# A change to a kernel

A Trainium2 kernel in Tile. Each change is traced through the code before it is run; then its result is given, and at the end why.

## The inputs

From the reference program:

~~~python
D_MODEL = 1024
BATCH = 1
SEQ = 512
DEPTH = 2
HEAD_DIM = 64
NSA_HEADS = 8
NSA_KV_GROUPS = 2
NSA_HPG = NSA_HEADS // NSA_KV_GROUPS
CMP_LEN = 32
CMP_STRIDE = 16
CMP_HIDDEN = 256
SEL_BLOCK = 64
SEL_TOPK = 16
WINDOW = 512
NSA_QBLOCK = 64
FORCE_BONUS = 1e4
GLA_HEADS = 4
GLA_DK = 32
GLA_DV = 64
GLA_RANK = 16
GLA_TAU = 16.0
GLA_CHUNK = 64
SG_GROUPS = 4
SG_CH = 64
SG_CHUNK = 128
NSA_W = NSA_HEADS * HEAD_DIM
GLA_W = GLA_HEADS * GLA_DV
SG_W = SG_GROUPS * SG_CH
D_MIX = NSA_W + GLA_W + SG_W
KV_W = NSA_KV_GROUPS * HEAD_DIM
IN_SIZES = (NSA_W, KV_W, KV_W, KV_W, KV_W, KV_W, KV_W, NSA_HEADS * 3,
            GLA_HEADS * GLA_DK, GLA_HEADS * GLA_DK, GLA_W, GLA_RANK, GLA_W, 2 * SG_W)
D_IN = sum(IN_SIZES)
D_FF = -(-8 * D_MODEL // (3 * 256)) * 256
ROPE_THETA = 10000.0
NORM_EPS = 1e-6
kernel_name = "hybrid_nsa_gla_gmlp_trunk"
_drawn_inputs = setup_inputs
def setup_inputs(seed: int = 0) -> dict:
    key = jax.random.key(seed)
    ks = jax.random.split(key, 32)
    L = DEPTH
    res = (2.0 * DEPTH) ** -0.5
    def nrm(k, shape, scale):
        return jax.random.normal(k, shape, jnp.float32) * scale
    def gain(k, shape):
        return 1.0 + nrm(k, shape, 0.02)
    return {
        "x": nrm(ks[0], (BATCH, SEQ, D_MODEL), 1.0),
        "attn_norm": gain(ks[1], (L, D_MODEL)),
        "w_in": nrm(ks[2], (L, D_MODEL, D_IN), D_MODEL ** -0.5),
        "cmp_pos_k": nrm(ks[3], (L, CMP_LEN, HEAD_DIM), 0.1),
        "cmp_w1_k": nrm(ks[4], (L, CMP_LEN * HEAD_DIM, CMP_HIDDEN), (CMP_LEN * HEAD_DIM) ** -0.5),
        "cmp_w2_k": nrm(ks[5], (L, CMP_HIDDEN, HEAD_DIM), CMP_HIDDEN ** -0.5),
        "cmp_pos_v": nrm(ks[6], (L, CMP_LEN, HEAD_DIM), 0.1),
        "cmp_w1_v": nrm(ks[7], (L, CMP_LEN * HEAD_DIM, CMP_HIDDEN), (CMP_LEN * HEAD_DIM) ** -0.5),
        "cmp_w2_v": nrm(ks[8], (L, CMP_HIDDEN, HEAD_DIM), CMP_HIDDEN ** -0.5),
        "gla_w_up": nrm(ks[9], (L, GLA_RANK, GLA_HEADS * GLA_DK), GLA_RANK ** -0.5),
        "gla_b_up": nrm(ks[10], (L, GLA_HEADS * GLA_DK), 0.1),
        "gla_norm": gain(ks[11], (L, GLA_DV)),
        "sg_ln_g": gain(ks[12], (L, SG_W)),
        "sg_ln_b": nrm(ks[13], (L, SG_W), 0.02),
        "sg_w": nrm(ks[14], (L, SG_GROUPS, SG_CHUNK, SG_CHUNK), SG_CHUNK ** -0.5),
        "sg_b": 1.0 + nrm(ks[15], (L, SG_GROUPS, SG_CHUNK), 0.1),
        "w_out": nrm(ks[16], (L, D_MIX, D_MODEL), D_MIX ** -0.5 * res),
        "ffn_norm": gain(ks[17], (L, D_MODEL)),
        "w_gate": nrm(ks[18], (L, D_MODEL, D_FF), D_MODEL ** -0.5),
        "w_up": nrm(ks[19], (L, D_MODEL, D_FF), D_MODEL ** -0.5),
        "w_down": nrm(ks[20], (L, D_FF, D_MODEL), D_FF ** -0.5 * res),
        "final_norm": gain(ks[21], (D_MODEL,)),
    }
def setup_inputs(seed=0):
    import zlib
    import numpy as np
    out = dict(_drawn_inputs(seed))
    spreads = {}
    factors = {'attn_norm': 4.717,
     'cmp_pos_k': 8.0,
     'cmp_pos_v': 12.782,
     'gla_b_up': 5.962,
     'gla_norm': 8.0,
     'sg_ln_g': 8.0,
     'sg_ln_b': 8.0,
     'ffn_norm': 4.949,
     'final_norm': 7.546}
    for name, (base, spread) in spreads.items():
        noise = np.random.default_rng([zlib.crc32(name.encode()), seed]).standard_normal(out[name].shape)
        drawn = base * np.exp(spread * noise) if base else spread * noise
        out[name] = __import__('jax').numpy.asarray(drawn.astype(out[name].dtype))
    for name, factor in factors.items():
        out[name] = (out[name] * factor).astype(out[name].dtype)
    return out
~~~

## The kernel

This version passes the check below. Parts that the changes do not touch are left out, as marked.

~~~python
import math
from contextlib import ExitStack
import numpy as np
import concourse.bass as bass
import concourse.tile as tile
from concourse import mybir
from concourse._compat import with_exitstack
F32 = mybir.dt.float32
F32R = mybir.dt.float32r
BF16 = mybir.dt.bfloat16
I32 = mybir.dt.int32
U8 = mybir.dt.uint8
AF = mybir.ActivationFunctionType
ALU = mybir.AluOpType
AX = mybir.AxisListType
P = 128
SEQ = 512
D = 1024
L = 2
KT = D // P
NT = SEQ // P
DFF = 2816
NF = DFF // P
H = 8
G = 2
HD = 64
NC_ = 31
GH = 4
DK = 32
# ... lines 30 to 40 stand in the diff
        ang = (pos.astype(np.float32)[:, None] * inv[None, :]).astype(np.float32).astype(np.float64)
        c, s = np.cos(ang), np.sin(ang)
        return np.concatenate([c, c, -s, s], axis=1).astype(np.float32)
    tok = rope_tab(np.arange(SEQ)).reshape(NT, P, 2, HD).transpose(1, 2, 0, 3)
    rope = np.ascontiguousarray(tok).reshape(P, 2 * NT * HD)
    cend = np.arange(NC_) * 16 + 31
    ct = rope_tab(np.concatenate([cend, cend]))
    ropec = np.zeros((P, 2 * HD), np.float32)
    ropec[: 2 * NC_] = ct
# ... lines 50 to 56 stand in the diff
            m = b + s
            if t >= m:
                tsel[m : t + 1, l, t] = 1
            else:
# ... lines 61 to 70 stand in the diff
    for n in range(NT):
# ... lines 72 to 87 stand in the diff
def trunk_kernel(ctx: ExitStack, tc: tile.TileContext, a, out, tap=None):
    nc = tc.nc
    sq_d = 1.0 / D
    cp = ctx.enter_context(tc.tile_pool(name="cp", bufs=1))
    wp = ctx.enter_context(tc.tile_pool(name="wp", bufs=1))
    kp = ctx.enter_context(tc.tile_pool(name="kp", bufs=1))
# ... lines 94 to 96 left out
    def nm(s):
        uid[0] += 1
        return f"{s}_{uid[0]}"
    PB = {"g": 2, "s": 3, "t": 2, "o": 1}
    def psum(tag):
# ... lines 102 to 113 stand in the diff
    o += NT * HD
    cosc = cf[:, o : o + HD]
    sinc = cf[:, o + HD : o + 2 * HD]
    o += 2 * HD
    bdm = cf[:, o : o + GH * DV]
    o += GH * DV
    triu = cf[:, o : o + P]
    o += P
    hones = cf[:, o : o + GH]
# ... lines 123 to 138 stand in the diff
    q.dma_start(raw0[32:40, 0:P], a["final_norm"].rearrange("(m p) -> m p", p=P))
    q.dma_start(raw0[40:48, 0:P], a["sg_b"].rearrange("l g p -> (l g) p"))
    for w_i, nmv in enumerate(("cmp_pos_k", "cmp_pos_v")):
        src = a[nmv].rearrange("l (b r) d -> (l b) r d", r=2)
# ... lines 143 to 151 left out
    def g_attn(l):
        return vec[:, 8 * l : 8 * l + 8]
    def g_ffn(l):
        return vec[:, 16 + 8 * l : 24 + 8 * l]
# ... lines 156 to 162 left out
    xT = cp.tile([P, KT, SEQ], F32, name="xT")
    def dbg(name, ap):
        if tap is not None and name in tap:
            nc.sync.dma_start(tap[name], ap)
    def rsqrt(dst, v, n):
        half_v = small(n, "nv", 2)
        nc.vector.tensor_scalar(half_v, v, -0.5, None, op0=ALU.mult)
        ib = small(n, "ni", 2, I32)
        nc.vector.tensor_scalar(ib, v.bitcast(I32), 1, None, op0=ALU.logical_shift_right)
        nc.vector.tensor_scalar(ib, ib, -1, 0x5F3759DF, op0=ALU.mult, op1=ALU.add)
        y = ib.bitcast(F32)
        t = small(n, "nt", 2)
        for it in range(3):
            nc.vector.tensor_tensor(t, y, y, op=ALU.mult)
            nc.vector.tensor_tensor(t, t, half_v, op=ALU.mult)
            d = dst if it == 2 else y
            nc.vector.scalar_tensor_tensor(d, t, 1.5, y, op0=ALU.add, op1=ALU.mult)
    def kt_tile():
        return kp.tile([P, 2, 2, SEQ], F32R, tag="kt", name=nm("kt"), bufs=6)
    def split_scaled(kt, kk, src, gcol):
        nc.scalar.activation(kt[:, kk, 0, :], src, AF.Copy, scale=gcol)
        nc.vector.scalar_tensor_tensor(kt[:, kk, 1, :], src, gcol, kt[:, kk, 0, :].bitcast(F32),
                                       op0=ALU.mult, op1=ALU.subtract)
    def split_psum(hi, lo, src):
        nc.scalar.copy(hi, src)
        nc.vector.tensor_tensor(lo, src, hi.bitcast(F32), op=ALU.subtract)
    def w_unit(n, loads):
# ... lines 190 to 197 stand in the diff
            nc.sync.dma_start(raw[:, 0 : nk * w].rearrange("p (k c) -> p k c", k=nk),
                              mat[r0 : r0 + nk * P, c0 : c0 + w].rearrange("(k p) c -> p k c", p=P))
        hl = w_unit(nk * w, loads)
        return hl[:, :, 0 : nk * w].rearrange("p s (k c) -> p s k c", k=nk)
    def mm3(ps, lh, ll, rh, rl, start, stop):
        nc.tensor.matmul(ps, lh, rh, start=start, stop=False)
        nc.tensor.matmul(ps, lh, rl, start=False, stop=False)
        nc.tensor.matmul(ps, ll, rh, start=False, stop=stop)
    class Norm:
        def __init__(self):
            self.acc = sm.tile([P, SEQ], F32, tag="nacc", name=nm("nacc"), bufs=1)
            self.n = 0
        def add(self, src):
            if self.n == 0:
                nc.scalar.activation(self.acc, src, AF.Square)
            else:
                s = sm.tile([P, SEQ], F32, tag="nsq", name=nm("nsq"), bufs=1)
                nc.scalar.activation(s, src, AF.Square)
                nc.gpsimd.tensor_tensor(self.acc, self.acc, s, op=ALU.add)
            self.n += 1
        def finish(self):
            ps = psum("t")
            for t in range(NT):
                nc.tensor.matmul(ps[:, t : t + 1], self.acc[:, t * P : (t + 1) * P], ones1, start=True, stop=True)
            v = small(NT, "nvar", 2)
            nc.vector.tensor_scalar(v, ps[:, 0:NT], sq_d, EPS, op0=ALU.mult, op1=ALU.add)
            self.r = small(NT, "rstd", 2)
            rsqrt(self.r, v, NT)
            return self.r
        def broadcast(self):
            ps = psum("t")
            for t in range(NT):
                nc.tensor.matmul(ps[:, t * P : (t + 1) * P], self.r[:, t : t + 1].to_broadcast([P, P]), ident,
                                 start=True, stop=True)
# ... lines 232 to 254 stand in the diff
            nrm.add(xT[:, m, :])
            if kts is not None:
                split_scaled(kts[m // 2], m % 2, xT[:, m, :], gcols[:, m : m + 1])
    def o_transposed(src, kt):
        for kk in range(2):
# ... lines 260 to 263 left out
    def mixer(l, norm, xkt):
        w_in = a["w_in"][l]
        rstd = norm.finish()
        rb = norm.broadcast()
        rh = small(NT, "rh", 2)
        nc.vector.tensor_scalar(rh, rstd, 0.5, None, op0=ALU.mult)
        rq = small(NT, "rq", 2)
        nc.vector.tensor_scalar(rq, rstd, 0.125, None, op0=ALU.mult)
# ... lines 272 to 276 left out
        def proj_tok(units, width, evac):
            ks = [(u, k0, kk) for u, k0, nk in units for kk in range(nk)]
            for t in range(NT):
                ps = psum("g")
                for n, (u, k0, kk) in enumerate(ks):
# ... lines 282 to 288 stand in the diff
            for k in range(KT):
                for b in range(2):
# ... lines 291 to 297 stand in the diff
                us.append((w_rows(w_in, k0 * P, nk, c0, w), k0, nk))
                k0 += nk
            return us
        with tc.tile_pool(name=f"mx{l}", bufs=1) as mp:
            def tmp(n=SEQ, dt=F32):
                return mp.tile([P, SEQ], dt, tag="tmp", name=nm("tmp"), bufs=6)[:, 0:n]
            vst = mp.tile([P, NT, 2, G, 2, HD], F32R, name=nm("vst"))
            kcst = mp.tile([P, 2, G, 32], F32R, name=nm("kcst"))
# ... lines 306 to 316 stand in the diff
                wps = psum("t")
                for g in range(4):
                    nc.tensor.transpose(wps[:, g * P : (g + 1) * P], wraw[:, g * P : (g + 1) * P], ident)
# ... lines 320 to 359 left out
                for w_i, nmw in enumerate("kv"):
                    blk = ap.tile([P, 16, G, NC_], F32, tag="blk", name=nm("blk"), bufs=1)
                    for g in range(G):
                        for lp in range(2):
                            base = kvT[w_i][g * 64 : (g + 1) * 64, :]
                            src = bass.AP(tensor=base.tensor, offset=base.offset + lp,
                                          ap=[list(base.ap[0]), [2, 16], [16, NC_]])
# ... lines 367 to 383 stand in the diff
                    nc.scalar.dma_start(w2, a["cmp_w2_" + nmw][l].rearrange("(k p) d -> p k d", p=P))
                    tp = psum("t")
                    for kk in range(2):
# ... lines 387 to 393 stand in the diff
                            nc.tensor.matmul(cps[0:62, 0:HD], hT[:, kk, :], w2[:, kk, :], start=kk == 0, stop=kk == 1)
                        c1 = tmp(HD)[0:62]
                        c2 = tmp(HD)[0:62]
# ... lines 397 to 410 left out
                    else:
# ... lines 412 to 420 left out
                        for g in range(G):
# ... lines 422 to 426 left out
                            for h in range(GH):
                                r = slice(32 * h, 32 * h + 32)
                                nc.scalar.copy(vcb[r, g, h, 0, :], cps[r, 0:HD])
                                nc.vector.tensor_tensor(vcb[r, g, h, 1, :], cps[r, 0:HD], vcb[r, g, h, 0, :].bitcast(F32),
                                                        op=ALU.subtract)
# ... lines 432 to 444 stand in the diff
                    rc = rstd[:, t : t + 1]
                    nc.scalar.activation(gates[:, t, :], ps[:, 0:24], AF.Tanh, scale=rh[:, t : t + 1])
                    nc.scalar.activation(gv[:, t, :], ps[:, 24:280], AF.Copy, scale=rc)
# ... lines 448 to 485 left out
                def ev_gr(t, ps):
# ... lines 487 to 489 left out
                    nc.scalar.activation(rs, ps[:, 0:256], AF.Copy, scale=rh[:, t : t + 1])
                    nc.vector.scalar_tensor_tensor(sr[:, t, :], th, 1.0, rs, op0=ALU.add, op1=ALU.mult)
                    nc.gpsimd.tensor_tensor(sr[:, t, :].rearrange("p (h d) -> p h d", h=GH),
# ... lines 493 to 499 stand in the diff
                qk = tmp()
                nc.gpsimd.tensor_tensor(qk, qkT[0], qkT[1], op=ALU.mult)
                dps = psum("s")
                for t in range(NT):
# ... lines 504 to 510 stand in the diff
                ats = []
                for n in range(2):
                    at_ = gp.tile([P, GH, P], F32, name=nm("at"))
                    nc.gpsimd.memset(at_, 0.0)
# ... lines 515 to 540 stand in the diff
                    for lv, s in enumerate(LEVELS):
                        nb = 64 // s
                        ps = psum("t")[:, 0:256]
# ... lines 544 to 556 left out
                    if t < NT - 1:
# ... lines 558 to 563 left out
                        if t == 0:
                            nc.vector.tensor_tensor(sbd, sps, bdm, op=ALU.mult)
                        else:
# ... lines 567 to 573 stand in the diff
                nc.vector.tensor_reduce(oss, osq, axis=AX.X, op=ALU.add)
                nc.vector.tensor_scalar(oss, oss, 1.0 / DV, EPS, op0=ALU.mult, op1=ALU.add)
                orr = small(16, "orr", 1)
# ... lines 577 to 582 left out
            def ev_b(t, ps):
# ... lines 584 to 592 left out
                for b in range(2):
                    k3 = p4[:, b, 0, :].rearrange("p (g d) -> p g d", g=2)
                    a1 = t1[:, b * P : (b + 1) * P].rearrange("p (g d) -> p g d", g=2)
                    a2 = t2[:, b * P : (b + 1) * P].rearrange("p (g d) -> p g d", g=2)
                    nc.vector.scalar_tensor_tensor(a1, k3, rc, cosb[:, t, :].unsqueeze(1).to_broadcast([P, 2, 64]),
                                                   op0=ALU.mult, op1=ALU.mult)
                    nc.vector.scalar_tensor_tensor(a2[:, :, 0:32], k3[:, :, 32:64], rc,
                                                   sinb[:, t, 0:32].unsqueeze(1).to_broadcast([P, 2, 32]),
                                                   op0=ALU.mult, op1=ALU.mult)
# ... lines 602 to 646 stand in the diff
                    for hh in range(2):
                        hs = slice(64 * hh, 64 * hh + 64)
                        ls = slice(64 - 64 * hh, 128 - 64 * hh)
# ... lines 650 to 657 stand in the diff
                            c = cs[:, i * P + h4 * 32 : i * P + (h4 + 1) * 32]
                            qs = qst[g][:, h4, i * P : (i + 1) * P]
                            nc.tensor.matmul(c, qs, kcst[:, 0, g, :], start=True, stop=False, skip_group_check=True)
# ... lines 661 to 663 left out
                    nmx = small(16, "cnm", 2)
# ... lines 665 to 677 left out
                    nc.vector.tensor_tensor(pc3, pc3, cd.unsqueeze(2).to_broadcast([P, 16, 32]), op=ALU.mult)
                    ps = psum("t")
                    for i in range(NT):
# ... lines 681 to 749 stand in the diff
        with tc.tile_pool(name=f"ff{l}", bufs=1) as fp:
            for f0, nf in ((0, 8), (8, 8), (16, 6)):
                acts = []
# ... lines 753 to 774 left out
                for m in range(KT):
                    u = w_rows(a["w_down"][l], f0 * P, nf, m * P, P)
                    ps = psum("t")
                    for k in range(nf):
                        mm3(ps, u[:, 0, k, :], u[:, 1, k, :], acts[k][:, 0, :], acts[k][:, 1, :], k == 0, k == nf - 1)
                    residual_out(m, ps, g_next, kts_next, nrm_next if last else None)
    for l in range(L):
# ... lines 782 to 788 stand in the diff
            xkt = [kt_tile() for _ in range(4)]
            ffn(l, fnorm, fkt, xkt, norm, g_attn(l + 1))
        else:
            ffn(l, fnorm, fkt, None, norm, None)
        dbg(f"xb{l}", xT)
    with tc.tile_pool(name="fin", bufs=1) as fp:
        rstd = norm.finish()
# ... lines 796 to 799 left out
                t_ = fp.tile([P, SEQ], F32, tag="xg", name=nm("xg"), bufs=8)
# ... lines 801 to 828 left out
~~~

## The check

Each version is built for the chip and then run in the instruction-level simulator with its race detector on. The run must end, and the outputs must be finite and agree with the reference within bounds. A version can fail by a data race, a semaphore race, a deadlock, NaN or inf, wrong values, a read of memory that it has not written, or a refusal by the build. The simulator fills memory that was never written with NaN and refuses most reads of bytes that still belong to an earlier tile. Tile gives a tile its slot at its first write; tiles of one tag take their slots in the order in which the code first writes them, while other ready work may be reordered; a deadlock over slots is found when the kernel is built.

## Change 1, to the kernel above

~~~diff
--- before.py
+++ after.py
@@ -30,11 +30,13 @@
 DV = 64
 EPS = 1e-6
 NEG = -1e30
+WPRI = 400
+EPRI = 600
+JS = 2
 LEVELS = (64, 32, 16, 8, 4, 2, 1)
 C_Q, C_KC, C_VC, C_KS, C_GT, C_GQ, C_GV, C_GA, C_GR, C_UV = (
     0, 512, 640, 768, 1280, 1304, 1560, 1816, 1832, 2088)
 def shape_constants():
-    import ml_dtypes
     half = HD // 2
     inv = (1.0 / (np.float32(10000.0) ** (np.arange(half, dtype=np.float32) / np.float32(half)))).astype(np.float32)
     def rope_tab(pos):
@@ -50,7 +52,7 @@
     j = np.arange(P)
     i = np.arange(P)
     tsel = np.zeros((P, 9, P), np.float32)
-    lmask = np.zeros((P, 7, 64), np.uint8)
+    lmask = np.zeros((P, 7, 64), np.float32)
     for l, s in enumerate(LEVELS):
         for t in range(P):
             b = t // (2 * s) * (2 * s)
@@ -61,10 +63,10 @@
                 tsel[t + 1 : m, l, t] = 1
         up = np.array([b * 2 * s + s + r for b in range(P // (2 * s)) for r in range(s)])
         ub = up // (2 * s)
-        lmask[:, l, :] = ((j[:, None] // (2 * s) == ub[None, :]) & (j[:, None] % (2 * s) < s)).astype(np.uint8)
+        lmask[:, l, :] = ((j[:, None] // (2 * s) == ub[None, :]) & (j[:, None] % (2 * s) < s)).astype(np.float32)
     tsel[:, 7, :] = j[:, None] > i[None, :]
     tsel[:, 8, :] = j[:, None] <= i[None, :]
-    eye8 = np.eye(P, dtype=np.uint8)
+    eye8 = np.eye(P, dtype=np.float32)
     masks8 = np.concatenate([lmask.reshape(P, 448), eye8], axis=1)
     t = np.arange(SEQ).reshape(NT, P)
     cm = np.zeros((P, NT, 32), np.float32)
@@ -72,16 +74,16 @@
         bad = (np.concatenate([cend, [10 ** 6]])[None, :] > t[n][:, None])
         cm[:, n, :] = np.where(bad, NEG, 0.0)
     dm = np.where(i[None, :] > j[:, None], NEG, 0.0)
-    mb = np.concatenate([np.eye(P), dm, cm.reshape(P, -1)], axis=1).astype(ml_dtypes.bfloat16)
+    mb = np.concatenate([np.eye(P), dm, cm.reshape(P, -1)], axis=1).astype(np.float32)
     hb = np.zeros((P, GH, DV), np.float32)
     hones = np.zeros((P, GH), np.float32)
     for h in range(GH):
         hb[h * DK : (h + 1) * DK, h] = 1
         hones[h * DK : (h + 1) * DK, h] = 1
     triu = (j[:, None] <= i[None, :]).astype(np.float32)
-    cf = np.concatenate([np.eye(P, dtype=np.float32), rope, ropec, hb.reshape(P, -1), triu, hones,
+    cf = np.concatenate([rope, ropec, hb.reshape(P, -1), triu, hones,
                          np.ones((P, 1), np.float32)], axis=1).astype(np.float32)
-    return {"cf": cf, "tsel": tsel.reshape(P, -1), "m8": masks8, "mb": mb}
+    return {"eye": np.eye(P, dtype=np.float32), "cf": cf, "tsel": tsel.reshape(P, -1), "cm": np.concatenate([masks8, mb], axis=1).astype(np.float32)}
 class K:
     pass
 @with_exitstack
@@ -102,12 +104,11 @@
         return pp.tile([P, 512], F32, tag=tag, name=nm("ps" + tag), bufs=PB[tag])
     def small(n, tag, bufs=4, dt=F32):
         return sm.tile([P, n], dt, tag=tag, name=nm(tag), bufs=bufs)
+    ident = cp.tile([P, P], F32, name="ident")
+    nc.sync.dma_start(ident, a["eye"])
     ncf = a["cf"].shape[1]
     cf = cp.tile([P, ncf], F32, name="cf")
-    nc.sync.dma_start(cf, a["cf"])
     o = 0
-    ident = cf[:, 0:P]
-    o = P
     cosb = cf[:, o : o + NT * HD].rearrange("p (t d) -> p t d", t=NT)
     o += NT * HD
     sinb = cf[:, o : o + NT * HD].rearrange("p (t d) -> p t d", t=NT)
@@ -123,16 +124,20 @@
     o += GH
     ones1 = cf[:, o : o + 1]
     mb = cp.tile([P, 2 * P + NT * 32], BF16, name="mb")
-    nc.scalar.dma_start(mb, a["mb"])
     identb = mb[:, 0:P]
     dmask = mb[:, P : 2 * P]
     cmask = mb[:, 2 * P :].rearrange("p (t c) -> p t c", t=NT)
     m8 = cp.tile([P, 448 + P], U8, name="m8")
-    nc.scalar.dma_start(m8, a["m8"])
+    def load_constants():
+        nc.sync.dma_start(cf, a["cf"])
+        cmr = wp.tile([P, 1024], F32, tag="raw", name="cmr", bufs=3)
+        nc.sync.dma_start(cmr[:, 0 : 448 + 3 * P + NT * 32], a["cm"])
+        nc.gpsimd.tensor_copy(mb, cmr[:, 448 + P : 448 + 3 * P + NT * 32])
+        nc.gpsimd.tensor_copy(m8, cmr[:, 0 : 448 + P])
     lmask = m8[:, 0:448].rearrange("p (l i) -> p l i", l=7)
     eye8 = m8[:, 448:]
-    raw0 = wp.tile([P, 1024], F32, tag="raw", name="vec_raw", bufs=3)
-    nc.vector.memset(raw0[:, 0:256], 0.0)
+    raw0 = wp.tile([P, 2, 1024], F32, tag="hl", name="vec_raw", bufs=4)[:, 0, 0 : 2 * P]
+    nc.vector.memset(raw0, 0.0)
     q = nc.scalar
     q.dma_start(raw0[0:16, 0:P], a["attn_norm"].rearrange("l (m p) -> (l m) p", p=P))
     q.dma_start(raw0[16:32, 0:P], a["ffn_norm"].rearrange("l (m p) -> (l m) p", p=P))
@@ -190,8 +195,9 @@
         raw = wp.tile([P, 1024], F32, tag="raw", name=nm("raw"), bufs=3)
         loads(raw)
         hl = wp.tile([P, 2, 1024], F32R, tag="hl", name=nm("hl"), bufs=4)
-        nc.scalar.copy(hl[:, 0, 0:n], raw[:, 0:n])
-        nc.vector.tensor_tensor(hl[:, 1, 0:n], raw[:, 0:n], hl[:, 0, 0:n].bitcast(F32), op=ALU.subtract)
+        with tc.high_priority(offset=WPRI):
+            nc.scalar.copy(hl[:, 0, 0:n], raw[:, 0:n])
+            nc.vector.tensor_tensor(hl[:, 1, 0:n], raw[:, 0:n], hl[:, 0, 0:n].bitcast(F32), op=ALU.subtract)
         return hl
     def w_rows(mat, r0, nk, c0, w):
         def loads(raw):
@@ -232,23 +238,37 @@
             rb = sm.tile([P, SEQ], F32, tag="rb", name=nm("rb"), bufs=1)
             nc.scalar.copy(rb, ps)
             return rb
-    norm = Norm()
+    class TokNorm(Norm):
+        def finish(self):
+            v = small(NT, "nvar", 2)
+            nc.vector.tensor_scalar(v, self.ssq, sq_d, EPS, op0=ALU.mult, op1=ALU.add)
+            self.r = small(NT, "rstd", 2)
+            rsqrt(self.r, v, NT)
+            return self.r
+    norm = TokNorm()
+    norm.ssq = small(NT, "xssq", 1)
     xkt = [kt_tile() for _ in range(4)]
-    xraw = []
-    for t in range(NT):
-        if t < 3:
-            r = wp.tile([P, 1024], F32, tag="raw", name=nm("raw"), bufs=3)
-        else:
-            r = wp.tile([P, 2, 1024], F32, tag="hl", name=nm("hl"), bufs=4)[:, 0, :]
-        nc.sync.dma_start(r, a["x"][0, t * P : (t + 1) * P, :])
-        xraw.append(r)
-    for m in range(KT):
-        ps = psum("s")
+    with tc.tile_pool(name="x0", bufs=1) as xp:
         for t in range(NT):
-            nc.tensor.transpose(ps[:, t * P : (t + 1) * P], xraw[t][:, m * P : (m + 1) * P], ident)
-        nc.vector.tensor_copy(xT[:, m, :], ps)
-        norm.add(xT[:, m, :])
-        split_scaled(xkt[m // 2], m % 2, xT[:, m, :], g_attn(0)[:, m : m + 1])
+            tk = slice(t * P, (t + 1) * P)
+            r = xp.tile([P, D], F32, name=nm("xr"))
+            nc.sync.dma_start(r, a["x"][0, tk, :])
+            for hf in range(2):
+                m4 = slice(4 * hf, 4 * hf + 4)
+                ps = psum("s")
+                for m in range(4):
+                    nc.tensor.transpose(ps[:, m * P : (m + 1) * P], r[:, (4 * hf + m) * P : (4 * hf + m + 1) * P], ident)
+                p3 = ps.rearrange("p (m t) -> p m t", m=4)
+                xg = xp.tile([P, 4, P], F32, tag="xg", name=nm("xg"), bufs=3)
+                nc.vector.tensor_tensor(xg, p3, g_attn(0)[:, m4].unsqueeze(2).to_broadcast([P, 4, P]), op=ALU.mult)
+                nc.scalar.copy(xT[:, m4, tk], p3)
+                for k2 in range(2):
+                    kt = xkt[2 * hf + k2]
+                    src = xg[:, 2 * k2 : 2 * k2 + 2, :]
+                    nc.scalar.copy(kt[:, :, 0, tk], src)
+                    nc.vector.tensor_tensor(kt[:, :, 1, tk], src, kt[:, :, 0, tk].bitcast(F32), op=ALU.subtract)
+            sq = xp.tile([P, D], F32, tag="xq", name=nm("xq"), bufs=1)
+            nc.scalar.activation(sq, r, AF.Square, accum_out=norm.ssq[:, t : t + 1])
     def residual_out(m, ps, gcols, kts, nrm):
         nc.vector.tensor_tensor(xT[:, m, :], xT[:, m, :], ps, op=ALU.add)
         if nrm is not None:
@@ -282,7 +302,8 @@
                     k = k0 + kk
                     mm3(ps[:, 0:width], xst(k, 0, t), xst(k, 1, t), u[:, 0, kk, :], u[:, 1, kk, :],
                         n == 0, n == KT - 1)
-                evac(t, ps)
+                with tc.high_priority(offset=EPRI):
+                    evac(t, ps)
         def proj_feat(c0, evac):
             us = [w_rows(w_in, k0 * P, 4, c0, 256) for k0 in (0, 4)]
             ps = [psum("g") for _ in range(2)]
@@ -291,7 +312,8 @@
                     u = us[k // 4][:, :, k % 4, b * P : (b + 1) * P]
                     mm3(ps[b], u[:, 0], u[:, 1], xs(k, 0), xs(k, 1), k == 0, k == KT - 1)
             for b in range(2):
-                evac(b, ps[b])
+                with tc.high_priority(offset=EPRI):
+                    evac(b, ps[b])
         def units(c0, w, nks):
             us, k0 = [], 0
             for nk in nks:
@@ -306,11 +328,17 @@
             vcb = mp.tile([P, G, GH, 2, HD], F32R, name=nm("vcb"))
             gates = mp.tile([P, NT, 24], F32, name=nm("gates"))
             okt = {}
+            gv = mp.tile([P, NT, 256], F32, tag="PT", name=nm("gv"), bufs=3)
+            sr = mp.tile([P, NT, 256], F32, tag="PT", name=nm("sr"), bufs=3)
+            wup = mp.tile([17, P], F32, name=nm("wup"))
+            gn = mp.tile([P, HD], F32, name=nm("gn"))
             with tc.tile_pool(name=f"ma{l}", bufs=1) as ap:
                 kvT = [ap.tile([P, SEQ], F32, name=nm("kvT")) for _ in range(2)]
                 def ev_kv(b, ps):
                     nc.vector.tensor_tensor(kvT[b], ps, rb, op=ALU.mult)
                 proj_feat(C_KC, ev_kv)
+                if l == 0:
+                    load_constants()
                 uv = ap.tile([P, NT, SEQ], F32, name=nm("uv"))
                 wraw = tmp()
                 nc.scalar.dma_start(wraw.rearrange("p (g j) -> p g j", g=4), a["sg_w"][l].rearrange("g i j -> i g j"))
@@ -367,17 +395,15 @@
                             pt = pos_t(w_i, l, g != lp)[g * 64 : (g + 1) * 64, :]
                             nc.vector.tensor_tensor(blk[lp * 64 : (lp + 1) * 64, :, g, :], src,
                                                     pt.unsqueeze(2).to_broadcast([64, 16, NC_]), op=ALU.add)
-                    bhl = ap.tile([P, 2, 16, G * NC_], F32R, tag="bhl", name=nm("bhl"), bufs=1)
                     bf = blk.rearrange("p a g c -> p a (g c)")
-                    nc.scalar.copy(bhl[:, 0], bf)
-                    nc.vector.tensor_tensor(bhl[:, 1], bf, bhl[:, 0].bitcast(F32), op=ALU.subtract)
                     w1 = a["cmp_w1_" + nmw][l]
                     ps = psum("o")[0 : 2 * NC_, 0:256]
                     for u in range(4):
-                        wu = w_rows(w1, u * 512, 4, 0, 256)
+                        wu = ap.tile([P, 4, 256], F32, tag="w1", name=nm("w1"), bufs=3)
+                        nc.sync.dma_start(wu, w1[u * 512 : (u + 1) * 512, :].rearrange("(k p) c -> p k c", p=P))
                         for kk in range(4):
                             s = u * 4 + kk
-                            mm3(ps, bhl[:, 0, s, :], bhl[:, 1, s, :], wu[:, 0, kk, :], wu[:, 1, kk, :], s == 0, s == 15)
+                            nc.tensor.matmul(ps, bf[:, s, :], wu[:, kk, :], start=s == 0, stop=s == 15)
                     hid = tmp(256)
                     nc.scalar.activation(hid[0 : 2 * NC_, :], ps, AF.Gelu_apprx_tanh)
                     w2 = ap.tile([P, 2, HD], F32, tag="w2", name=nm("w2"), bufs=2)
@@ -387,7 +413,7 @@
                         nc.tensor.transpose(tp[:, kk * 62 : (kk + 1) * 62], hid[0 : 2 * NC_, kk * P : (kk + 1) * P],
                                             ident[0 : 2 * NC_, 0 : 2 * NC_])
                     if w_i == 0:
-                        hT = ap.tile([P, 2, 62], F32, name=nm("hT"))
+                        hT = tmp(124).rearrange("p (k c) -> p k c", k=2)
                         nc.vector.tensor_copy(hT, tp[:, 0:124].rearrange("p (k c) -> p k c", k=2))
                         cps = psum("s")
                         for kk in range(2):
@@ -432,13 +458,9 @@
                 dbg(f"kc{l}", kcst.bitcast(F32).rearrange("p a g c -> p (a g c)"))
                 dbg(f"vc{l}", vcb.bitcast(F32).rearrange("p g h s d -> p (g h s d)"))
             with tc.tile_pool(name=f"mg{l}", bufs=1) as gp:
-                gv = gp.tile([P, NT, 256], F32, name=nm("gv"))
-                sr = gp.tile([P, NT, 256], F32, name=nm("sr"))
                 gaT = tmp()[0:17]
-                wup = gp.tile([17, P], F32, name=nm("wup"))
                 nc.scalar.dma_start(wup[0:16, :], a["gla_w_up"][l])
                 nc.scalar.dma_start(wup[16:17, :], a["gla_b_up"][l : l + 1, :])
-                gn = gp.tile([P, HD], F32, name=nm("gn"))
                 nc.scalar.dma_start(gn, a["gla_norm"][l : l + 1, :].to_broadcast([P, HD]))
                 gps = psum("o")
                 def ev_c1(t, ps):
@@ -493,7 +515,7 @@
                                             sr[:, t, :].rearrange("p (h d) -> p h d", h=GH),
                                             gn.unsqueeze(1).to_broadcast([P, GH, HD]), op=ALU.mult)
                 proj_tok(units(C_GR, 256, (4, 4)), 256, ev_gr)
-                tself = gp.tile([P, 9 * P], F32, tag="E", name=nm("tself"), bufs=1)
+                tself = gp.tile([P, 9 * P], F32, tag="E", name=nm("tself"), bufs=2)
                 nc.scalar.dma_start(tself, a["tsel"])
                 tsel = gp.tile([P, 9 * P], F32R, name=nm("tsel"))
                 nc.gpsimd.tensor_scalar(tsel, tself, 1.0, None, op0=ALU.mult)
@@ -504,7 +526,7 @@
                     nc.tensor.matmul(dps[:, 4 * t : 4 * t + 4], qk[:, t * P : (t + 1) * P], hones, start=True, stop=True)
                 diag = gp.tile([P, NT, GH], F32, name=nm("diag"))
                 nc.vector.tensor_copy(diag, dps[:, 0:16].rearrange("p (t h) -> p t h", t=NT))
-                osb = gp.tile([P, NT, 256], F32, name=nm("osb"))
+                osb = mp.tile([P, NT, 256], F32, tag="PT", name=nm("osb"), bufs=3)
                 sbd = gp.tile([P, 256], F32, name=nm("sbd"))
                 qbd = gp.tile([P, GH, P], F32, name=nm("qbd"))
                 nc.gpsimd.memset(qbd, 0.0)
@@ -515,26 +537,29 @@
                     ats.append(at_)
                 for t in range(NT):
                     tk = slice(t * P, (t + 1) * P)
-                    E = gp.tile([P, 9, P], F32, tag="E", name=nm("E"), bufs=1)
+                    E = gp.tile([P, 9, P], F32, tag="E", name=nm("E"), bufs=2)
                     for c0, c1 in ((0, 4), (4, 8), (8, 9)):
                         ps = psum("s")[:, 0 : (c1 - c0) * P]
                         nc.tensor.matmul(ps, ghl[:, 0, tk], tsel[:, c0 * P : c1 * P], start=True, stop=False)
                         nc.tensor.matmul(ps, ghl[:, 1, tk], tsel[:, c0 * P : c1 * P], start=False, stop=True)
                         nc.scalar.activation(E[:, c0:c1, :].rearrange("p l i -> p (l i)"), ps, AF.Exp, scale=1.0 / 16)
-                    xk = gp.tile([P, 8, P], F32, tag="xk", name=nm("xk"), bufs=1)
-                    nc.vector.tensor_tensor(xk, E[:, 0:8, :], qkT[1][:, tk].unsqueeze(1).to_broadcast([P, 8, P]), op=ALU.mult)
                     for h in range(GH):
                         r = slice(32 * h, 32 * h + 32)
-                        nc.gpsimd.tensor_scalar(qbd[r, h, :], qkT[0][r, tk], 1.0, None, op0=ALU.mult)
+                        nc.scalar.copy(qbd[r, h, :], qkT[0][r, tk])
                     xqs = []
-                    for lv, s in enumerate(LEVELS):
-                        nb = 64 // s
-                        xq = gp.tile([P, GH, 64], F32, tag="xq", name=nm("xq"), bufs=4)
-                        xqs.append(xq)
-                        ev = E[:, lv, :].rearrange("p (b u s) -> p b u s", u=2, s=s)[:, :, 1, :]
-                        qv = qbd.rearrange("p h (b u s) -> p h b u s", u=2, s=s)[:, :, :, 1, :]
-                        xv = xq.rearrange("p h (b s) -> p h b s", s=s)
-                        nc.vector.tensor_tensor(xv, qv, ev.unsqueeze(1).to_broadcast([P, GH, nb, s]), op=ALU.mult)
+                    xk = E[:, 0:8, :]
+                    for l0, l1 in ((0, 4), (4, 8)):
+                        for lv in range(l0, min(l1, 7)):
+                            s = LEVELS[lv]
+                            nb = 64 // s
+                            xq = gp.tile([P, GH, 64], F32, tag="xq", name=nm("xq"), bufs=4)
+                            xqs.append(xq)
+                            ev = E[:, lv, :].rearrange("p (b u s) -> p b u s", u=2, s=s)[:, :, 1, :]
+                            qv = qbd.rearrange("p h (b u s) -> p h b u s", u=2, s=s)[:, :, :, 1, :]
+                            xv = xq.rearrange("p h (b s) -> p h b s", s=s)
+                            nc.vector.tensor_tensor(xv, qv, ev.unsqueeze(1).to_broadcast([P, GH, nb, s]), op=ALU.mult)
+                        nc.vector.tensor_tensor(xk[:, l0:l1], xk[:, l0:l1],
+                                                qkT[1][:, tk].unsqueeze(1).to_broadcast([P, l1 - l0, P]), op=ALU.mult)
                     at = ats[t % 2]
                     nc.vector.copy_predicated(at, eye8.unsqueeze(1).to_broadcast([P, GH, P]),
                                               diag[:, t, :].unsqueeze(2).to_broadcast([P, GH, P]))
@@ -567,7 +592,7 @@
                             sm_ = tmp(256)
                             nc.vector.tensor_tensor(sm_, sps, bdm, op=ALU.mult)
                             nc.vector.scalar_tensor_tensor(sbd, sbd, E[:, 8, 127:128], sm_, op0=ALU.mult, op1=ALU.add)
-                osq = gp.tile([P, 16, DV], F32, tag="xk", name=nm("osq"), bufs=1)
+                osq = gp.tile([P, 16, DV], F32, tag="E", name=nm("osq"), bufs=2)
                 ov = osb.rearrange("p t (h d) -> p (t h) d", h=GH)
                 nc.scalar.activation(osq, ov, AF.Square)
                 oss = small(16, "oss", 1)
@@ -602,45 +627,44 @@
                     nc.vector.scalar_tensor_tensor(a2[:, :, 32:64], k3[:, :, 0:32], rc,
                                                    sinb[:, t, 32:64].unsqueeze(1).to_broadcast([P, 2, 32]),
                                                    op0=ALU.mult, op1=ALU.mult)
-                kr = mp.tile([P, 2 * G * HD], F32, tag="kr", name=nm("kr"), bufs=4)
-                nc.gpsimd.tensor_tensor(kr, t1, t2, op=ALU.add)
-                krs.append(kr)
-            krs = []
+                nc.gpsimd.tensor_tensor(kr[:, t, :], t1, t2, op=ALU.add)
+            kr = mp.tile([P, NT, 2 * G * HD], F32, name=nm("kr"))
             proj_tok(units(C_KS, 512, (2, 2, 2, 2)), 512, ev_b)
-            qrs = []
-            def ev_q(t, ps):
-                q3 = ps.rearrange("p (h d) -> p h d", h=H)
-                rc = rq[:, t : t + 1]
-                t1 = mp.tile([P, SEQ], F32, tag="qr", name=nm("qr"), bufs=4)
-                t2 = tmp()
-                a1 = t1.rearrange("p (h d) -> p h d", h=H)
-                a2 = t2.rearrange("p (h d) -> p h d", h=H)
-                nc.vector.scalar_tensor_tensor(a1, q3, rc, cosb[:, t, :].unsqueeze(1).to_broadcast([P, H, 64]),
-                                               op0=ALU.mult, op1=ALU.mult)
-                nc.vector.scalar_tensor_tensor(a2[:, :, 0:32], q3[:, :, 32:64], rc,
-                                               sinb[:, t, 0:32].unsqueeze(1).to_broadcast([P, H, 32]),
-                                               op0=ALU.mult, op1=ALU.mult)
-                nc.vector.scalar_tensor_tensor(a2[:, :, 32:64], q3[:, :, 0:32], rc,
-                                               sinb[:, t, 32:64].unsqueeze(1).to_broadcast([P, H, 32]),
-                                               op0=ALU.mult, op1=ALU.mult)
-                nc.gpsimd.tensor_tensor(t1, t1, t2, op=ALU.add)
-                qrs.append(t1)
-            proj_tok(units(C_Q, 512, (2, 2, 2, 2)), 512, ev_q)
             with tc.tile_pool(name=f"mt{l}", bufs=1) as tp_:
-                qst = [kp.tile([P, GH, SEQ], F32R, tag="kt", name=nm("qst"), bufs=6) for _ in range(G)]
                 kst = [[tp_.tile([P, 2, SEQ], F32R, name=nm("kst")) for _ in range(2)] for _ in range(G)]
+                def prep_k(g, b):
+                    kd = tmp()
+                    c = (b * G + g) * HD
+                    nc.vector.tensor_copy(kd.rearrange("p (t r d) -> p t r d", t=NT, r=2),
+                                          kr[:, :, c : c + HD].unsqueeze(2).to_broadcast([P, NT, 2, HD]))
+                    ps = psum("t")
+                    for t in range(NT):
+                        nc.tensor.transpose(ps[:, t * P : (t + 1) * P], kd[:, t * P : (t + 1) * P], ident)
+                    split_psum(kst[g][b][:, 0, :], kst[g][b][:, 1, :], ps)
                 for g in range(G):
                     for b in range(2):
-                        kd = tmp()
-                        kd4 = kd.rearrange("p (t r d) -> p t r d", t=NT, r=2)
-                        for t in range(NT):
-                            c = (b * G + g) * HD
-                            nc.gpsimd.tensor_copy(kd4[:, t], krs[t][:, c : c + HD].unsqueeze(1).to_broadcast([P, 2, HD]))
-                        ps = psum("t")
-                        for t in range(NT):
-                            nc.tensor.transpose(ps[:, t * P : (t + 1) * P], kd[:, t * P : (t + 1) * P], ident)
-                        split_psum(kst[g][b][:, 0, :], kst[g][b][:, 1, :], ps)
-                for hp in range(H // 2):
+                        prep_k(g, b)
+                qrs = []
+                def ev_q(t, ps):
+                    q3 = ps.rearrange("p (h d) -> p h d", h=H)
+                    rc = rq[:, t : t + 1]
+                    t1 = mp.tile([P, SEQ], F32, tag="qr", name=nm("qr"), bufs=4)
+                    t2 = tmp()
+                    a1 = t1.rearrange("p (h d) -> p h d", h=H)
+                    a2 = t2.rearrange("p (h d) -> p h d", h=H)
+                    nc.vector.scalar_tensor_tensor(a1, q3, rc, cosb[:, t, :].unsqueeze(1).to_broadcast([P, H, 64]),
+                                                   op0=ALU.mult, op1=ALU.mult)
+                    nc.vector.scalar_tensor_tensor(a2[:, :, 0:32], q3[:, :, 32:64], rc,
+                                                   sinb[:, t, 0:32].unsqueeze(1).to_broadcast([P, H, 32]),
+                                                   op0=ALU.mult, op1=ALU.mult)
+                    nc.vector.scalar_tensor_tensor(a2[:, :, 32:64], q3[:, :, 0:32], rc,
+                                                   sinb[:, t, 32:64].unsqueeze(1).to_broadcast([P, H, 32]),
+                                                   op0=ALU.mult, op1=ALU.mult)
+                    nc.gpsimd.tensor_tensor(t1, t1, t2, op=ALU.add)
+                    qrs.append(t1)
+                proj_tok(units(C_Q, 512, (2, 2, 2, 2)), 512, ev_q)
+                qst = [kp.tile([P, GH, SEQ], F32R, tag="kt", name=nm("qst"), bufs=6) for _ in range(G)]
+                def prep_q(hp):
                     ps = psum("t")
                     for t in range(NT):
                         nc.tensor.transpose(ps[:, t * P : (t + 1) * P], qrs[t][:, hp * P : (hp + 1) * P], ident)
@@ -650,8 +674,8 @@
                         h = 2 * hp + hh
                         nc.scalar.copy(qst[h // GH][hs, h % GH, :], ps[hs, :])
                         nc.vector.tensor_tensor(qst[h // GH][ls, h % GH, :], ps[hs, :], qst[h // GH][hs, h % GH, :].bitcast(F32), op=ALU.subtract)
-                pcT = []
-                for g in range(G):
+                pcT = {}
+                def prep_c(g):
                     cs = psum("s")
                     for i in range(NT):
                         for h4 in range(GH):
@@ -681,69 +705,109 @@
                         nc.tensor.transpose(ps[:, i * P : (i + 1) * P], pc[:, i * P : (i + 1) * P], ident)
                     pt = tp_.tile([P, 2, SEQ], F32R, tag="pcT", name=nm("pcT"), bufs=2)
                     split_psum(pt[:, 0, :], pt[:, 1, :], ps)
-                    pcT.append(pt)
-                for hp in range(H // 2):
-                    if hp % 2 == 0:
-                        okt[hp // 2] = kt_tile()
+                    pcT[g] = pt
+                def scores(h, br):
+                    g, h4 = h // GH, h % GH
+                    den = small(NT, "den", 4)
+                    rr = small(NT, "rr", 4)
+                    pr = [None] * NT
+                    for i0 in (2, 0):
+                        for i in (i0 + 1, i0):
+                            n = P * (i + 1)
+                            S = psum("s")
+                            qs = qst[g][:, h4, i * P : (i + 1) * P]
+                            nc.tensor.matmul(S[:, 0:n], qs, kst[g][br][:, 0, 0:n], start=True, stop=False)
+                            nc.tensor.matmul(S[:, 0:n], qs, kst[g][br][:, 1, 0:n], start=False, stop=False)
+                            nc.tensor.matmul(S[:, n - P : n], identb, dmask, start=False, stop=True)
+                            nmx = small(1, "nmx", 8)
+                            nc.vector.tensor_reduce(nmx, S[:, 0:n], axis=AX.X, op=ALU.max, negate=True)
+                            pr[i] = tp_.tile([P, n], F32, tag=f"P{i}", name=nm("P"), bufs=2)
+                            nc.scalar.activation(pr[i], S[:, 0:n], AF.Exp, bias=nmx, accum_out=den[:, i : i + 1])
+                        r2 = rr[:, i0 : i0 + 2]
+                        nc.vector.reciprocal(r2, den[:, i0 : i0 + 2])
+                        nc.vector.tensor_tensor(r2, r2, gates[:, i0 : i0 + 2, 3 * h + 1 + br], op=ALU.mult)
+                        for i in (i0 + 1, i0):
+                            if i == NT - 1:
+                                nc.gpsimd.tensor_tensor(pr[i], pr[i], rr[:, i : i + 1].to_broadcast([P, SEQ]), op=ALU.mult)
+                            else:
+                                nc.vector.tensor_scalar(pr[i], pr[i], rr[:, i : i + 1], None, op0=ALU.mult)
+                    return pr
+                def weigh(O, h, br, pr):
+                    g = h // GH
+                    for js in ((2, 3), (1,), (0,)):
+                        T = psum("t")
+                        c = 0
+                        for j in js:
+                            for i in range(j, NT):
+                                nc.tensor.transpose(T[:, c : c + P], pr[i][:, j * P : (j + 1) * P], ident)
+                                c += P
+                        if js[0] < JS:
+                            pt = mp.tile([P, 2, c], F32R, tag="PT", name=nm("PT"), bufs=3)
+                            split_psum(pt[:, 0, :], pt[:, 1, :], T[:, 0:c])
+                        else:
+                            pf = mp.tile([P, c], F32, tag="PT", name=nm("PT"), bufs=3)
+                            nc.scalar.copy(pf, T[:, 0:c])
+                        c = 0
+                        for j in js:
+                            n = SEQ - j * P
+                            lhs = vst[:, j, br, g].rearrange("p s d -> p (s d)")
+                            if js[0] < JS:
+                                nc.tensor.matmul(O[:, j * P : SEQ], lhs, pt[:, 0, c : c + n], start=False, stop=False)
+                                nc.tensor.matmul(O[:, j * P : SEQ], lhs, pt[:, 1, c : c + n], start=False, stop=br == 1 and j == 0)
+                            else:
+                                nc.tensor.matmul(O[:, j * P : SEQ], lhs.bitcast(F32), pf[:, c : c + n],
+                                                 start=False, stop=False)
+                            c += n
+                chains = [(h, br) for h in range(H) for br in range(2)]
+                prs = {}
+                def ahead(n):
+                    if n < len(chains):
+                        h, br = chains[n]
+                        if n == 0:
+                            prep_q(0)
+                        if h % 2 == 0 and br == 1 and 0 < h and h + 2 < H:
+                            prep_q(h // 2 + 1)
+                        prs[n] = scores(h, br)
+                        if n == 0:
+                            prep_q(1)
+                            prep_c(0)
+                        if n == 7:
+                            prep_c(1)
+                ahead(0)
+                for n, (h, br) in enumerate(chains):
+                    ahead(n + 1)
+                    g, h4, hp, hh = h // GH, h % GH, h // 2, h % 2
+                    if br == 0:
+                        if h % 4 == 0:
+                            okt[hp // 2] = kt_tile()
+                        if hh == 0:
+                            oc = tmp()
+                        O = psum("o")
+                        lhs = vcb[:, g, h4].rearrange("p s d -> p (s d)")
+                        nc.tensor.matmul(O, lhs, pcT[g][:, 0, :], start=True, stop=False)
+                        nc.tensor.matmul(O, lhs, pcT[g][:, 1, :], start=False, stop=False)
+                    weigh(O, h, br, prs.pop(n))
+                    if br == 0:
+                        continue
                     kt = okt[hp // 2]
-                    oc = tmp()
-                    for hh in range(2):
-                        h = 2 * hp + hh
-                        g, h4 = h // GH, h % GH
-                        O = psum("o")
-                        first = True
-                        for br in range(2):
-                            den = small(NT, "den", 4)
-                            ps_ = []
-                            for i in range(NT):
-                                n = P * (i + 1)
-                                S = psum("s")
-                                qs = qst[g][:, h4, i * P : (i + 1) * P]
-                                nc.tensor.matmul(S[:, 0:n], qs, kst[g][br][:, 0, 0:n], start=True, stop=False)
-                                nc.tensor.matmul(S[:, 0:n], qs, kst[g][br][:, 1, 0:n], start=False, stop=False)
-                                nc.tensor.matmul(S[:, n - P : n], identb, dmask, start=False, stop=True)
-                                nmx = small(1, "nmx", 8)
-                                nc.vector.tensor_reduce(nmx, S[:, 0:n], axis=AX.X, op=ALU.max, negate=True)
-                                p_ = tp_.tile([P, n], F32, tag=f"P{i}", name=nm("P"), bufs=2)
-                                nc.scalar.activation(p_, S[:, 0:n], AF.Exp, bias=nmx, accum_out=den[:, i : i + 1])
-                                ps_.append(p_)
-                            rr = small(NT, "rr", 4)
-                            nc.vector.reciprocal(rr, den)
-                            nc.vector.tensor_tensor(rr, rr, gates[:, :, 3 * h + 1 + br], op=ALU.mult)
-                            for i in range(NT):
-                                nc.gpsimd.tensor_scalar(ps_[i], ps_[i], rr[:, i : i + 1], None, op0=ALU.mult)
-                            for j in range(NT):
-                                n = SEQ - j * P
-                                T = psum("t")[:, 0:n]
-                                for i in range(j, NT):
-                                    nc.tensor.transpose(T[:, (i - j) * P : (i - j + 1) * P],
-                                                        ps_[i][:, j * P : (j + 1) * P], ident)
-                                pt = tp_.tile([P, 2, n], F32R, tag="PT", name=nm("PT"), bufs=3)
-                                split_psum(pt[:, 0, :], pt[:, 1, :], T)
-                                lhs = vst[:, j, br, g].rearrange("p s d -> p (s d)")
-                                nc.tensor.matmul(O[:, j * P : SEQ], lhs, pt[:, 0, :], start=first, stop=False)
-                                nc.tensor.matmul(O[:, j * P : SEQ], lhs, pt[:, 1, :], start=False, stop=False)
-                                first = False
-                        lhs = vcb[:, g, h4].rearrange("p s d -> p (s d)")
-                        nc.tensor.matmul(O, lhs, pcT[g][:, 0, :], start=False, stop=False)
-                        nc.tensor.matmul(O, lhs, pcT[g][:, 1, :], start=False, stop=True)
-                        hs = slice(64 * hh, 64 * hh + 64)
-                        ls = slice(64 - 64 * hh, 128 - 64 * hh)
-                        nc.scalar.copy(oc[hs, :], O[ls, :])
-                        nc.vector.tensor_tensor(oc[hs, :], oc[hs, :], O[hs, :], op=ALU.add)
-                    split_psum(kt[:, hp % 2, 0, :], kt[:, hp % 2, 1, :], oc)
-                    dbg(f"nsa{l}_{hp}", oc)
+                    hs = slice(64 * hh, 64 * hh + 64)
+                    ls = slice(64 - 64 * hh, 128 - 64 * hh)
+                    nc.scalar.copy(oc[hs, :], O[ls, :])
+                    nc.vector.tensor_tensor(oc[hs, :], oc[hs, :], O[hs, :], op=ALU.add)
+                    if hh == 1:
+                        split_psum(kt[:, hp % 2, 0, :], kt[:, hp % 2, 1, :], oc)
+                        dbg(f"nsa{l}_{hp}", oc)
             return okt
-    def out_proj(l, okt, kts, nrm):
-        w = a["w_out"][l]
-        for m in range(KT):
-            u = w_rows(w, 0, 8, m * P, P)
-            ps = psum("g")
-            order = (4, 5, 6, 7, 0, 1, 2, 3)
-            for n, k in enumerate(order):
-                o_ = okt[k // 2]
-                mm3(ps, u[:, 0, k, :], u[:, 1, k, :], o_[:, k % 2, 0, :], o_[:, k % 2, 1, :], n == 0, n == KT - 1)
-            residual_out(m, ps, g_ffn(l), kts, nrm)
+    def out_proj(l, okt, k0, kts, nrm):
+        for mq in range(KT // 2):
+            u = w_rows(a["w_out"][l], k0 * P, 4, mq * 256, 256)
+            for b in range(2):
+                ps = psum("g")
+                for kk in range(4):
+                    o_ = okt[(k0 + kk) // 2]
+                    mm3(ps, u[:, 0, kk, b * P : (b + 1) * P], u[:, 1, kk, b * P : (b + 1) * P],
+                        o_[:, kk % 2, 0, :], o_[:, kk % 2, 1, :], kk == 0, kk == 3)
+                residual_out(2 * mq + b, ps, g_ffn(l), kts, nrm)
     def ffn(l, norm, xkt, kts_next, nrm_next, g_next):
         norm.finish()
         rb = norm.broadcast()
@@ -782,7 +846,8 @@
         okt = mixer(l, norm, xkt)
         fnorm = Norm()
         fkt = [kt_tile() for _ in range(4)]
-        out_proj(l, okt, fkt, fnorm)
+        out_proj(l, okt, 4, None, None)
+        out_proj(l, okt, 0, fkt, fnorm)
         dbg(f"xa{l}", xT)
         norm = Norm()
         if l < L - 1:
~~~

### Trace

1. The hunks in order.
- Constants: `WPRI`, `EPRI`, `JS = 2`; masks become float32; inputs `eye`, `cm` replace `m8`, `mb`.
- `ident` gets its own tile and DMA; the `cf` DMA moves into `load_constants`, which also casts `cmr` (tag `raw`) into `mb` (BF16) and `m8` (U8); `raw0` moves to tag `hl`.
- `w_unit`, `proj_tok`, `proj_feat`: priority blocks only.
- `TokNorm`, `norm.ssq`; x loading per token tile, pool `x0`, PSUM tag `s`.
- `gv`, `sr`, `osb` move to `mp`, tag `PT`, bufs 3; `wup`, `gn` move to `mp`; `load_constants()` after `proj_feat(C_KC, ev_kv)` for `l == 0`.
- Compression: `bhl` removed, fp32 matmul with tag `w1`; `hT` from `tmp`.
- GLA: tag `E` bufs 2, `xk` in place in `E`, `qbd` on ScalarE, `osq` into tag `E`.
- Attention: `kr` one tile, `prep_k/q/c`, `scores`, `weigh`, `ahead`; PSUM `s`, `t`, `o`.
- `out_proj` split into k0 = 4 and k0 = 0.

2. Is `cf` read before `load_constants`? Layer 0 runs `TokNorm.finish`, which reads `self.ssq` and not `ones1`. `broadcast` reads `ident`, now loaded separately. `ev_kv` reads `rb`. Lines 143 to 151 and 272 to 276 are left out; no printed line reads `cf`, `mb` or `m8` early.

3. The `cm` columns: `masks8` is 448 + 128 = 576, `mb` is 128 + 128 + 128 = 384, total 960 = 448 + 3P + NT·32, inside 1024. `mb` takes 576:960 (384 wide, matching `2 * P + NT * 32`), `m8` takes 0:576. Both GpSimd copies stay in SBUF. `raw0` is 256 wide and fully memset.

4. The x loop. For t = 0, hf = 0 four transposes fill the bank. `nc.vector.tensor_tensor(xg, p3, ...)` and `nc.scalar.copy(xT[:, m4, tk], p3)` read one bank from two engines. The Trainium skill, page "PSUM — Partial Sum Buffer", states that two engines on one bank and quadrant collide even when both read. Both accesses go through one Tile PSUM tile, whose same-bank pairs of two engines Tile serializes. `kt = xkt[2 * hf + k2]` receives m = 4hf + 2k2 + kk, which equals the old `xkt[m // 2]`, `m % 2`. At t = 3 all of `xT`, `xkt` and `ssq[:, 0:4]` are written. `ssq` is the sum of squares per token on partitions, the layout the old `ps[:, t : t + 1]` had.

5. Compression: `bf[:, s, :]` is [128, 62], `wu[:, kk, :]` is [128, 256], output [62, 256]; `start=s == 0` opens the group. `blk` is fully written by the (g, lp) loop.

6. In-place `xk`. For (0, 4) levels 0 to 3 are read into `xq`, then overwritten; for (4, 8) levels 4 to 6 are read, then 4 to 7 overwritten. Each `ev` read precedes its overwrite, and `E[:, 8]` is untouched.

7. Can `xq` (bufs 4) deadlock? The fifth `xq` needs the release of the first, read by the level matmul (lines 544 to 556, left out), which needs `xk[:, 0:4]`. That multiply is emitted before the fifth `xq`, so slot 0 can free. The same slot pressure of seven tiles on four slots existed before, with the evacuations on later lines; scheduling is not bound to program order across tags.

8. Tag `E`, two slots, order `tself`, E0 to E3, `osq`. `tself` is released after the `tsel` copy, E(t) after its own trip. No cycle.

9. Tag `PT`, three slots: `gv`, `sr`, `osb` are live together, exactly three. The first `weigh` tile `pf` waits for a release that depends only on GLA work, which needs nothing from attention. Sizes: [NT, 256] fp32 is 4096 bytes, [2, 512] is 4096 bytes. The SBUF total cannot be formed, since lines 94 to 96 and several tiles are left out.

10. Tag `kt`, six slots. During projections `xkt` holds 4, `okt[2]`, `okt[3]` hold 2 (their creation is left out). After `proj_tok(units(C_Q, ...))` the four `xkt` release; `qst` takes 2, `okt[0]` (h = 0) and `okt[1]` (h = 4) take 2: six. Write order: `qst[0]` in `prep_q(0)`, `okt[0]` at n = 3, `qst[1]` in `prep_q(2)`, `okt[1]` at n = 11; four free slots cover all four.

11. The `ahead` schedule. n = 0: `prep_q(0)`, `scores(0, 0)`, `prep_q(1)`, `prep_c(0)`, which needs heads 0 to 3: present. n = 5 (h = 2, br = 1): `prep_q(2)`. n = 7: `prep_c(1)`. n = 9 (h = 4, br = 1): `prep_q(3)`. For h = 6, `h + 2 < H` fails.

12. Does `prep_c(1)` find its operands? It runs `for h4 in range(GH)` with `qs = qst[g][:, h4, i * P : (i + 1) * P]`, g = 1: heads 4 to 7. `prep_q(hp)` writes `qst[h // GH][.., h % GH, :]` for h = 2hp, 2hp + 1. At n = 7 only hp = 0, 1, 2 have been emitted, so `qst[1][:, 0:2]` is written and `qst[1][:, 2:4]` is not; `prep_q(3)` comes two calls later, at n = 9. Tile tracks dependencies in program order, so the later write is ordered after the read, not before it. The matmuls for h4 = 2, 3 read bytes that `qst[1]` has not written.

13. What those bytes hold: `qst[1]` takes a `kt` slot released by an `xkt` tile, fully written in step 4. The bytes at h4 = 2, 3 still belong to that earlier tile, and the simulator refuses such a read. This occurs in layer 0 on every schedule.

14. `scores`: pairs (3, 2) then (1, 0) write `den` columns before `reciprocal(r2, ...)`. Tags `P0` to `P3` have two slots, for prs[n] and prs[n + 1]; prs[n + 2] is emitted after `weigh(n)`. Heads for `scores` are ready: h = 4 at n = 8 after `prep_q(2)`, h = 6 at n = 12 after `prep_q(3)`.

15. `weigh`: js (2, 3) gives c = 256 + 128 = 384, (1,) 384, (0,) 512, all within a bank. `O` opens with a full-width `start=True`, later matmuls accumulate, `stop` falls on br = 1, j = 0. `lhs.bitcast(F32)` pairs with the F32 `pf`. Tag `o` has one slot, released by the `oc` reads before the next head.

16. `out_proj`: k0 = 4 reads `okt[2]`, `okt[3]` and adds into `xT` with `nrm` None; k0 = 0 reads `okt[0]`, `okt[1]` and then norms and splits. Units are 4 × 256 = 1024. `fkt[0]` is first written in the second call, after `qst`, `okt[2]`, `okt[3]` release four slots.

17. Weighing. A refusal for space or a slot deadlock would come first, at build, but no printed line establishes either. The certain fault is step 12: `prep_c(1)` at n == 7 reads heads 6 and 7 of `qst[1]` before `prep_q(3)` at n = 9, in a slot still holding `xkt` data. The forecast is a refused read of another tile's bytes.

Verdict before the run: it reads memory that it has not written, or goes out of bounds (chance of passing: 3 in 100).

### Result

The version read memory that it had not written, or went out of bounds.

~~~text
RuntimeError: Attempt to read data for sbuf tensor qst_329_1727 (id: 233) accessed memory that's potentially conflicting with
  - kt_6_97 (line 186, id: 16)
~~~

## Trying a fix

Steps 12 and 13 found this fault: `qst_329_1727` is `qst[1]`, and `kt_6_97` is the `xkt` tile whose slot it took. A repair must place `prep_c(1)` after `prep_q(3)` and before chain 8 multiplies `pcT[1]`; `ahead(9)` meets both.

~~~diff
--- before.py
+++ after.py
@@ -772,5 +772,5 @@
                             prep_q(1)
                             prep_c(0)
-                        if n == 7:
+                        if n == 9:
                             prep_c(1)
                 ahead(0)
~~~

`ahead(9)` runs `prep_q(3)` before its scores, so all four heads of `qst[1]` are written when `prep_c(1)` reads them. The loop calls it before chain 8 opens `O`, so `pcT[1]` exists in time. No tile or size is added, and `oc` of heads 2 and 3 is no longer in use. Slot order over tags `s` and `t` shifts slightly. The remaining risk is a later fault or a tolerance miss that the early stop hid. Chance of passing: 86 in 100.

The patched version passed the check.

The run confirms that the new place of `prep_c(1)` ends the refused read; the patched version was not run on a chip. The patch cures the fault. It gives up lead: `prep_c(1)` is now emitted just before chain 8's `O` matmuls. By the code, emitting `prep_q(3)` before `prep_c(1)` at `n == 7` would also mend it; that was not run. The message prints generated tile names, with their ids and one line number. The patch moves only `prep_c(1)`, whose query tile is `qst[1]`, and so bears out that name; that `kt_6_97` is an `xkt` tile is read from the code.

## Why change 1 failed

The deciding rule comes from the code: every `prep_q` of a group must be emitted before that group's `prep_c`, because `prep_c` loops over all four heads. Before the change, one loop ran all four `hp` trips first, and that protected these reads. A chip would be harmed too (not run): the compressed scores of heads 6 and 7 would be computed from stale data.

The trace in hindsight. The forecast was right. Steps 11 to 13 decided it, and their numbers recount correctly. Steps 2, 7, 9 and 10 rested on left-out lines (early readers of `cf`, the `xq` consumers, the SBUF total, the creation of `okt[2]` and `okt[3]`). The program was built and ran, which settles the doubts on space and slot deadlock. The patched version differs only in `ahead`, so the rest of the change hid no fault that the check detects. The trace named no second fault.

To carry over. When preparation loops are split into functions and interleaved by an index schedule, list for each call the slices it writes and reads, and run the schedule by hand. A consumer that loops over a whole group needs every producer of that group emitted before it.
